# A change to a kernel

A Trainium2 kernel in raw Bass. Each change is traced through the code before it is run; then its result is given, and at the end why.

## The inputs

From the reference program:

~~~python
D_MODEL = 1024
BATCH = 1
SEQ = 2048
DEPTH = 2
DEC_BATCH = 1
DEC_SEQ = 64
PAST_LEN = 2048
F32 = jnp.float32
CHUNK = 64
Q_BLOCK = 128
EPS = 1e-6
N_EVEN = (DEPTH + 1) // 2
N_ODD = DEPTH // 2
H_A = 4
DK_A = 128
DV_A = 128
CONV_W = 4
H_B = 8
Q_LORA = 384
KV_LORA = 256
D_NOPE = 64
D_ROPE = 32
DV_B = 64
ROPE_THETA = 10000.0
H_C = 8
DK_C = 128
DV_C = 128
W_A = H_A * DV_A
W_B = H_B * DV_B
W_C = H_C * DV_C
QKV_A = H_A * (2 * DK_A + DV_A)
IN_E_SPLITS = (QKV_A, H_A, H_A, W_A, Q_LORA, KV_LORA + D_ROPE, W_B)
IN_E = QKV_A + 2 * H_A + W_A + Q_LORA + KV_LORA + D_ROPE + W_B
IN_O = 2 * H_C * DK_C + 2 * W_C
kernel_name = 'hybrid_streaming_gdn_mla_hgrn2_step'
_drawn_inputs = setup_inputs
def setup_inputs(seed: int = 0) -> dict:
    key = jax.random.key(seed)
    ks = jax.random.split(key, 32)
    D = D_MODEL
    def nrm(k, shape, s):
        return jax.random.normal(k, shape, F32) * s
    dt0 = jnp.exp(jax.random.uniform(ks[16], (N_EVEN, H_A), F32, math.log(1e-3), math.log(1e-1)))
    return {
        'x_prompt': nrm(ks[0], (BATCH, SEQ, D), 1.0),
        'x_sample': nrm(ks[1], (DEC_BATCH, DEC_SEQ, D), 1.0),
        'c_prompt': nrm(ks[2], (BATCH, D), 1.0),
        'c_sample': nrm(ks[3], (DEC_BATCH, D), 1.0),
        'cache_ckv': nrm(ks[4], (N_EVEN, DEC_BATCH, PAST_LEN, KV_LORA), 1.0),
        'cache_kr': nrm(ks[5], (N_EVEN, DEC_BATCH, PAST_LEN, D_ROPE), 1.0),
        'state_delta': nrm(ks[6], (N_EVEN, DEC_BATCH, H_A, DK_A, DV_A), 0.1),
        'state_conv': nrm(ks[7], (N_EVEN, DEC_BATCH, CONV_W - 1, QKV_A), 1.0),
        'state_hgrn': nrm(ks[8], (N_ODD, DEC_BATCH, H_C, DK_C, DV_C), 0.1),
        'w_ada': nrm(ks[9], (DEPTH, D, 3 * D), 0.5 * D ** -0.5),
        'b_ada': nrm(ks[10], (DEPTH, 3 * D), 0.01),
        'g_pre': 1.0 + nrm(ks[11], (DEPTH, D), 0.01),
        'g_post': 1.0 + nrm(ks[12], (DEPTH, D), 0.01),
        'w_in_e': nrm(ks[13], (N_EVEN, D, IN_E), D ** -0.5),
        'conv_w': nrm(ks[14], (N_EVEN, CONV_W, QKV_A), CONV_W ** -0.5),
        'a_log': jnp.log(jax.random.uniform(ks[15], (N_EVEN, H_A), F32, 1.0, 16.0)),
        'dt_bias': dt0 + jnp.log(-jnp.expm1(-dt0)),
        'g_norm_a': 1.0 + nrm(ks[17], (N_EVEN, DV_A), 0.01),
        'g_q': 1.0 + nrm(ks[18], (N_EVEN, Q_LORA), 0.01),
        'w_uq': nrm(ks[19], (N_EVEN, Q_LORA, H_B * (D_NOPE + D_ROPE)), Q_LORA ** -0.5),
        'g_kv': 1.0 + nrm(ks[20], (N_EVEN, KV_LORA), 0.01),
        'w_ukv': nrm(ks[21], (N_EVEN, KV_LORA, H_B * (D_NOPE + DV_B)), KV_LORA ** -0.5),
        'w_out_e': nrm(ks[22], (N_EVEN, W_A + W_B, D), (W_A + W_B) ** -0.5),
        'w_in_o': nrm(ks[23], (N_ODD, D, IN_O), D ** -0.5),
        'lb_logits': nrm(ks[24], (DEPTH, H_C * DK_C), 0.1),
        'g_norm_c': 1.0 + nrm(ks[25], (N_ODD, DV_C), 0.01),
        'w_out_o': nrm(ks[26], (N_ODD, W_C, D), W_C ** -0.5),
    }
def setup_inputs(seed=0):
    import zlib
    import numpy as np
    out = dict(_drawn_inputs(seed))
    spreads = {}
    factors = {'cache_ckv': 4.759,
     'cache_kr': 8.0,
     'state_hgrn': 33.696,
     'g_pre': 3.876,
     'g_post': 147.438,
     'g_norm_a': 200.0,
     'g_q': 48.417,
     'g_kv': 32.091,
     'g_norm_c': 200.0,
     'a_log': 2.97}
    for name, (base, spread) in spreads.items():
        noise = np.random.default_rng([zlib.crc32(name.encode()), seed]).standard_normal(out[name].shape)
        drawn = base * np.exp(spread * noise) if base else spread * noise
        out[name] = __import__('jax').numpy.asarray(drawn.astype(out[name].dtype))
    for name, factor in factors.items():
        out[name] = (out[name] * factor).astype(out[name].dtype)
    return out
~~~

## The kernel

This version passes the check below. Parts that the changes do not touch are left out, as marked.

~~~python
from contextlib import ExitStack
import concourse.bass as bass
from concourse import mybir
F32 = mybir.dt.float32
I32 = mybir.dt.int32
ALU = mybir.AluOpType
ACT = mybir.ActivationFunctionType
AX = mybir.AxisListType.X
P = 128
D = 1024
KD = D // P
SEQ = 2048
NT = SEQ // P
TILES = NT + 1
SAMPLE = NT
DEC = 64
CH = 64
PAST = 2048
EPS = 1e-6
HA, DK = 4, 128
QKV = 3 * HA * DK
NCT = QKV // P
HB, NOPE, ROPE, DV = 8, 64, 32, 64
HQ = NOPE + ROPE
QL, KL = 384, 256
# ... lines 26 to 33 left out
class Links:
    def __init__(self, eng, sem, per, tile):
        self.eng, self.sem, self.per, self.k = eng, sem, per, 0
        self.base = tile * per
    def did(self, ins):
        ins.then_inc(self.sem, 1)
        self.k += 1
        return self.k
    def need(self, k):
        self.eng.wait_ge(self.sem, self.base + k)
    def link(self, ins):
        self.need(self.did(ins))
    def end(self):
        assert self.k == self.per, self.k
def stage(nc, ctx):
    def sb(name, shape, dt=F32):
        return ctx.enter_context(nc.sbuf_tensor(name, shape, dt))
# ... lines 51 to 53 left out
    def sem(name):
        sems.append(nc.alloc_semaphore(name))
        return sems[-1]
# ... lines 57 to 77 left out
def last(t):
    return isinstance(t, int) and t == SAMPLE
def cond(t):
    return 1 if last(t) else 0
def modulation(nc, io, keep, w_even, even_in):
    with ExitStack() as ctx:
        sb, ps, sem = stage(nc, ctx)
# ... lines 85 to 87 left out
        rows = sb("rows", [2, 3 * D])
# ... lines 89 to 99 left out
        rows_out, turned = sem("m_rows_out"), sem("m_turned")
        silu = sem("m_silu")
        used = sem("m_used")
        link = sem("m_link")
# ... lines 104 to 165 left out
        def _(dve):
            ln = Links(dve, link, 11, 0)
# ... lines 168 to 231 left out
    S = {n: sem(f"{tag}_{n}") for n in ("x_ms", "x_rs", "xn", "xT", "hT_a", "hT_v")}
    S["x_in"] = [sem(f"{tag}_x_in0"), sem(f"{tag}_x_in1")]
    return S
def in_even(nc, io, keep, scr, w, w_in):
    with ExitStack() as ctx:
        sb, ps, sem = stage(nc, ctx)
# ... lines 238 to 240 left out
        xp = sb("a_xp", [P, NCT, P + 3])
# ... lines 242 to 245 left out
        kv = sb("a_kv", [P, KL + ROPE])
# ... lines 247 to 251 left out
        cw = sb("a_cw", [P, 4, NCT])
# ... lines 253 to 258 left out
        xps = [ps("a_x0"), ps("a_x1")]
        bank = [ps(f"a_p{i}") for i in range(6)]
        S = norm_sems(sem, "a")
        cs_in = [sem("a_cs_in0"), sem("a_cs_in1")]
        stored = [sem("a_stored0"), sem("a_stored1")]
        const_in = sem("a_const_in")
        proj, act_out, kv_out = sem("a_proj"), sem("a_act_out"), sem("a_kv_out")
        conv, silu_q, hist = sem("a_conv"), sem("a_silu_q"), sem("a_hist")
        lat_ms, lat_rs, lat = sem("a_lat_ms"), sem("a_lat_rs"), sem("a_lat")
        link, hist_in, hist_out = sem("a_link"), sem("a_hist_in"), sem("a_hist_out")
        dve_norm, pool_norm, pe_tr, act_hT, dve_hT = norm_transpose(0, keep, xt, xn, ms, rs, hT, xps, S)
        block = ctx.enter_context(nc.Block())
        STORES = 6
        OUTS = 6
        @block.sync
        def _(sp):
            def load(t, p):
                if last(t):
                    sp.dma_start(xt[0:DEC, p, :], io["x_sample"][0]).then_inc(S["x_in"][p], 16)
# ... lines 278 to 281 left out
            sp.dma_start(gq[:, :], io["g_q"][0:1, :].to_broadcast([P, QL])).then_inc(const_in, 16)
            sp.dma_start(gkv[:, :], io["g_kv"][0:1, :].to_broadcast([P, KL])).then_inc(const_in, 16)
            for j in range(4):
                sp.dma_start(cw[:, j, :], io["conv_w"][0, j].rearrange("(c p) -> p c", p=P), allow_slow_non_contiguous=True).then_inc(const_in, 16)
            def step(t, p, i):
# ... lines 287 to 292 left out
                sp.wait_ge(act_out, (t + 1) * OUTS)
# ... lines 294 to 305 left out
            for p in range(2):
                sp.wait_ge(stored[p], (TILES + 1 - p) // 2 * STORES * 16)
        @block.gpsimd
        def _(pool):
            def conv_rows(dst, at, cols):
                for j in range(3):
                    pool.dma_start(dst[0, 0, j].rearrange("(c p) -> p c", p=P), xp[:, :, at + j], allow_slow_non_contiguous=True).then_inc(cols, 16)
            def step(t, p, i):
                if isinstance(t, int) and t == NT - 1:
                    pool_norm(pool, t + 1)
                    pool.wait_ge(act_out, t * OUTS + 3)
                    conv_rows(io["p_conv"], P, hist_out)
                    pool.wait_ge(hist, NT)
                    for j in range(3):
                        pool.dma_start(xp[:, :, j], io["state_conv"][0, 0, j].rearrange("(c p) -> p c", p=P), allow_slow_non_contiguous=True).then_inc(hist_in, 16)
                elif last(t):
                    pool.wait_ge(act_out, t * OUTS + 3)
                    conv_rows(io["s_conv"], DEC, hist_out)
                else:
                    pool_norm(pool, t + 1)
                pool.wait_ge(lat_ms, t + 1)
                pool.tensor_tensor(rs2[:, :], ms2[:, :], keep["mhalf"][:, 0:2], ALU.pow).then_inc(lat_rs, 1)
            pool_norm(pool, 0)
            tiles_of(pool, step)
            pool.wait_ge(hist_out, 6 * 16)
        @block.scalar
        def _(act):
            def step(t, p, i):
                act.wait_ge(hist, t)
                if last(t):
                    act.wait_ge(hist_out, 3 * 16)
                for g in range(3):
                    act.wait_ge(proj, t * 7 + g + 1)
                    act.copy(xp[:, 4 * g:4 * g + 4, 3:], bank[g][:, :].rearrange("p (c t) -> p c t", c=4)).then_inc(act_out, 1)
                if not last(t):
                    act_hT(act, t + 1, 1 - p)
                act.wait_ge(proj, t * 7 + 4)
                act.wait_ge(stored[p], i * (STORES * 16))
                act.copy(ba[:, p, :], bank[3][:, 0:8])
                act.activation(z[:, p, 0:504], bank[3][:, 8:512], ACT.Silu).then_inc(act_out, 1)
                act.wait_ge(proj, t * 7 + 5)
                act.wait_ge(lat, t)
                act.activation(z[:, p, 504:512], bank[4][:, 0:8], ACT.Silu)
                act.copy(cq[:, :], bank[4][:, 8:392]).then_inc(act_out, 1)
                act.wait_ge(conv, t + 1)
                act.activation(cv[:, p, :, :], cv[:, p, :, :], ACT.Silu).then_inc(silu_q, 1)
                act.wait_ge(proj, t * 7 + 7)
                act.activation(z[:, p, 512:1024], bank[0][:, :], ACT.Silu).then_inc(act_out, 1)
            act.wait_ge(S["xT"], 1)
            act_hT(act, 0, 0)
            tiles_of(act, step)
        @block.tensor
        def _(pe):
            def step(t, p, i):
                pe.wait_ge(S["hT_a"], t + 1)
                pe.wait_ge(S["hT_v"], t + 1)
                pe.wait_ge(act_out, t * OUTS)
# ... lines 363 to 366 left out
                                           hT[:, p, k, :], start=k == 0, stop=k == KD - 1)
                    mm.then_inc(proj, 1)
                if not last(t):
                    pe_tr(pe, t + 1)
                for g, (a, b) in enumerate(EVEN_GROUPS):
                    dst = bank[0] if g == 3 else bank[3 + g]
                    if g == 2:
                        pe.wait_ge(kv_out, t)
                    if g == 3:
                        pe.wait_ge(act_out, t * OUTS + 1)
                    for k in range(KD):
                        mm = pe.matmul(dst[:, 0:b - a], hT[:, p, k, :], w[:, k, a:b], start=k == 0, stop=k == KD - 1)
# ... lines 379 to 383 left out
        def _(dve):
            def step(t, p, i):
                ln = Links(dve, link, 6, t)
                if not last(t):
                    dve_norm(dve, t + 1, 1 - p, i + p)
                dve.wait_ge(act_out, t * OUTS + 3)
# ... lines 390 to 423 left out
            dve.wait_ge(const_in, 6 * 16)
# ... lines 425 to 434 left out
def delta(nc, io, keep, scr):
    H = HA
    FIRST, LAST = (0, 1, 2), (3, 4)
    with ExitStack() as ctx:
        sb, ps, sem = stage(nc, ctx)
        sc = sb("d_sc", [P, 4, 3 * H, P])
        za = sb("d_za", [P, 2, H, P])
        gcB = sb("d_gcB", [P, 4, H, P])
# ... lines 443 to 449 stand in the diff
        EB, Dm, Em = sb("d_EB", [P, 4, H, P]), sb("d_Dm", [P, H, P]), sb("d_Em", [P, H, P])
        vb, kb, kd, qe, A, MT = (sb(f"d_{n}", [P, 4, H, P]) for n in ("vb", "kb", "kd", "qe", "A", "MT"))
        M, T0, U0, XI = sb("d_M", [P, H, P]), sb("d_T0", [P, H, P]), sb("d_U0", [P, H, P]), sb("d_XI", [P, 5, H, P])
        T, U = sb("d_T", [P, 2, H, P]), sb("d_U", [P, 2, H, P])
        wT, u, vn = sb("d_wT", [P, H, P]), sb("d_u", [P, H, P]), sb("d_vn", [P, H, P])
        St, o, oj = sb("d_S", [P, H, P]), sb("d_o", [P, H, P]), sb("d_oj", [P, H, P])
# ... lines 456 to 468 stand in the diff
        heads = lambda b: b[:, :].rearrange("p (h t) -> p h t", h=H)
        state = lambda ap: ap.rearrange("h d e -> d h e")
        over_tiles = lambda ap: ap.unsqueeze(1).to_broadcast([P, TILES, H])
        every = lambda ap: ap.rearrange("p t h -> p (t h)")
        valid = lambda t: 0 <= t < TILES
        STEPS = range(-3, TILES)
        @block.sync
        def _(sp):
            def load_qkv(t):
                sp.dma_start(sc[:, t % 4, :, :], scr["qkv"][t]).then_inc(q_in[t % 4], 16)
            def load_g(t):
                rows = scr["gc"][t * H:(t + 1) * H, :].rearrange("h t -> (h t)").unsqueeze(0).to_broadcast([P, H * P])
                sp.dma_start(flat(gcB[:, t % 4, :, :]), rows).then_inc(g_in[t % 4], 16)
# ... lines 482 to 492 stand in the diff
            sp.dma_start(scr["gc"], gcT[:, :]).then_inc(gc_out, 16)
            sp.wait_ge(gc_out, 16)
            for t in range(4):
                load_g(t)
            for t in STEPS:
                if valid(t + 7):
                    sp.wait_ge(R["qkvT"], t + 4)
                    load_qkv(t + 7)
                    sp.wait_ge(R["ex"], t + 4)
# ... lines 502 to 504 left out
                if valid(t + 2):
                    sp.wait_ge(R["og"], t + 1)
                    load_z(t + 2)
                if t == NT - 1:
                    sp.wait_ge(R["S"], 2 * NT)
                    sp.dma_start(state(io["p_delta"][0, 0]), St[:, :, :]).then_inc(state_out, 16)
                    sp.wait_ge(state_out, 16)
                    sp.dma_start(St[:, :, :], state(io["state_delta"][0, 0])).then_inc(state_in, 16)
                sp.wait_ge(R["oTc"], t + 1)
                sp.dma_start(scr["oa"][t], flat(oT[:, t % 2, :, :])).then_inc(stored[t % 2], 16)
                if last(t):
                    sp.wait_ge(R["S"], 2 * NT + 1)
                    sp.dma_start(state(io["s_delta"][0, 0]), St[:, :, :]).then_inc(state_out, 16)
            sp.wait_ge(state_out, 32)
            sp.wait_ge(stored[0], (TILES + 1) // 2 * 16)
            sp.wait_ge(stored[1], TILES // 2 * 16)
        @block.gpsimd
        def _(pool):
            for n in range(5):
                pool.tensor_copy(XI[:, n, :, :], over_heads(keep["ident"][:, :], H))
            pool.tensor_copy(T0[:, :, :], over_heads(keep["ident"][:, :], H))
            pool.tensor_copy(U0[:, :, :], over_heads(keep["ident"][:, :], H)).then_inc(R["ident"], 1)
            for t in STEPS:
                a = t + 3
                if valid(a):
                    pool.wait_ge(R["ssm"], a + 1)
                    pool.tensor_tensor(r8[:, a % 2, :], ss8[:, a % 2, :], keep["mhalf"][:, :], ALU.pow).then_inc(R["r8"], 1)
                if valid(t):
                    pool.wait_ge(R["osm"], t + 1)
# ... lines 534 to 557 stand in the diff
                v.then_inc(R["vb"], 1)
            def normed(a):
                act.wait_ge(R["r8"], a + 1)
                since(act, R["kbd"], a)
                for h in range(2 * H):
                    bank = (A0, A1)[h // H]
                    v = act.activation(qk[:, h, :], bank[:, h % H * P:(h % H + 1) * P], ACT.Copy, scale=r8[:, a % 2, h:h + 1])
                v.then_inc(R["qkn"], 1)
# ... lines 566 to 572 stand in the diff
                act.wait_ge(R["qkT"], a + 1)
                since(act, R["kk"], a)
                since(act, R["qe"], a)
                act.copy(flat(qkT[:, 0:H, :]), A0[:, :])
                act.copy(flat(qkT[:, H:2 * H, :]), A1[:, :]).then_inc(R["qkTc"], 1)
            def M_columns(a):
                act.wait_ge(R["MTt"], a + 1)
                act.copy(flat(MT[:, a % 4, :, :]), A1[:, :]).then_inc(R["MTc"], 1)
            def first(b, n):
                act.wait_ge(R["TU1"], 3 * b + n + 1)
                act.copy(flat(T[:, b % 2, :, :]), BT[:, :])
                act.copy(flat(U[:, b % 2, :, :]), BU[:, :]).then_inc(R["K1"], 1)
            def second(c, n):
                act.wait_ge(R["TU2"], 2 * c + n - 2)
                if n == 3:
                    act.copy(flat(T[:, c % 2, :, :]), BT[:, :])
                act.copy(flat(U[:, c % 2, :, :]), BU[:, :]).then_inc(R["K2"], 1)
            def solved(c):
                act.wait_ge(R["wu"], c + 1)
                since(act, R["vn"], 2 * c)
                act.copy(flat(wT[:, :, :]), BX[:, :]).then_inc(R["wTc"], 1)
                act.copy(flat(u[:, :, :]), BO[:, :]).then_inc(R["wuc"], 1)
            def out_squares(t):
                act.wait_ge(R["o_ps"], t + 1)
                for h in range(H):
                    v = act.activation(oj[:, h, :], BO[:, h * P:(h + 1) * P], ACT.Square, scale=float(P) ** -0.5, accum_out=os4[:, h:h + 1])
# ... lines 599 to 611 stand in the diff
                if valid(a):
                    values(a)
                if valid(c):
                    second(c, 3)
# ... lines 616 to 630 left out
                if valid(b):
                    first(b, 2)
                if valid(c):
                    solved(c)
# ... lines 635 to 649 stand in the diff
                since(pe, R["MTc"], a)
                for n, bank in enumerate((A0, A1, A2)):
# ... lines 652 to 657 stand in the diff
                    mm = pe.transpose((A0, A1)[h // H][:, h % H * P:(h % H + 1) * P], qk[:, h, :], ident[:, :])
                mm.then_inc(R["qkT"], 1)
            def products(a):
                pe.wait_ge(R["qkTc"], a + 1)
                pe.wait_ge(R["vb"], a + 1)
                for h in range(H):
                    pe.matmul(A2[:, h * P:(h + 1) * P], qkT[:, H + h, :], qkT[:, H + h, :], start=True, stop=True)
                    mm = pe.matmul(A0[:, h * P:(h + 1) * P], qkT[:, H + h, :], qkT[:, h, :], start=True, stop=True)
                mm.then_inc(R["kk"], 1)
            def M_columns(a):
                pe.wait_ge(R["M"], a + 1)
                for h in range(H):
                    mm = pe.transpose(A1[:, h * P:(h + 1) * P], M[:, h, :], ident[:, :])
                mm.then_inc(R["MTt"], 1)
# ... lines 672 to 717 left out
            def chunk(t, c):
# ... lines 719 to 721 left out
                else:
# ... lines 723 to 725 left out
                    if last(t):
                        pe.wait_ge(state_in, 16)
# ... lines 728 to 731 left out
                mm.then_inc(R["wS"], 1)
                for h in range(H):
                    pe.matmul(BO[lo:hi, h * P:(h + 1) * P], qe[:, t % 4, h, lo:hi], St[:, h, :], start=h == 0, stop=False, skip_group_check=True)
            def into_state(t, c):
                lo, hi = c * CH, (c + 1) * CH
                pe.wait_ge(R["vn"], 2 * t + c + 1)
# ... lines 738 to 741 left out
                mm.then_inc(R["kv"], 1)
            def within(t):
                pe.wait_ge(R["A"], t + 1)
                for h in range(H):
                    mm = pe.matmul(BO[:, h * P:(h + 1) * P], A[:, t % 4, h, :], vn[:, h, :], start=False, stop=h == H - 1, skip_group_check=True)
                mm.then_inc(R["o_ps"], 1)
            def out_columns(t):
                pe.wait_ge(R["og"], t + 1)
                pe.wait_ge(R["S"], 2 * t + (1 if last(t) else 2))
                for h in range(H):
                    mm = pe.transpose(BS[:, h * P:(h + 1) * P], o[:, h, :], ident[:, :])
# ... lines 753 to 759 stand in the diff
                if valid(t):
                    chunk(t, 0)
                if valid(b):
# ... lines 763 to 792 left out
                if valid(b):
                    TU_first(b, 2)
                if valid(c):
# ... lines 796 to 805 stand in the diff
                dve.wait_ge(R["e8"], 1)
                dve.tensor_scalar(u8[:, :, :], e8[:, :, :], 1.0, None, ALU.add).then_inc(R["u8"], 1)
                dve.wait_ge(R["u8"], 1)
                ln.link(dve.reciprocal(beta[:, :, :], u8[:, :, 0:H]))
                ln.link(dve.tensor_scalar(nbeta[:, :, :], beta[:, :, :], -1.0, None, ALU.mult))
                ln.link(dve.tensor_scalar(w4[:, :, :], u8[:, :, H:8], -1.0, None, ALU.add))
                ln.link(dve.tensor_tensor(w4[:, :, :], e8[:, :, H:8], w4[:, :, :], ALU.subtract))
                dve.wait_ge(R["ln"], 1)
# ... lines 814 to 844 stand in the diff
                dve.tensor_tensor(kb[:, a % 4, :, :], qk[:, H:2 * H, :], bc(bg[:, a, :], P), ALU.mult)
                dve.tensor_tensor(kd[:, a % 4, :, :], qk[:, H:2 * H, :], bc(ek[:, a, :], P), ALU.mult).then_inc(R["kbd"], 1)
            def grown(a):
                dve.wait_ge(R["qkTc"], a + 1)
                dve.wait_ge(R["ex"], a + 1)
                since(dve, R["o_ps"], a - 3)
                dve.tensor_tensor(qe[:, a % 4, :, :], qkT[:, 0:H, :], EB[:, a % 4, :, :], ALU.mult).then_inc(R["qe"], 1)
            def into(dst, mask, src, at, done):
                dve.memset(hold[:, at:at + 1], 0.0)
                dve.copy_predicated(dst, mask.bitcast(I32).unsqueeze(1).to_broadcast([P, H, P]), src).then_inc(done, 1)
            def inner(a):
                dve.wait_ge(R["kk"], a + 1)
# ... lines 857 to 859 left out
                v.then_inc(R["M"], 1)
            def within(a):
                dve.tensor_tensor(A[:, a % 4, :, :], heads(A0), Em[:, :, :], ALU.mult).then_inc(R["A"], 1)
            def pairs(a):
                dve.wait_ge(R["M"], a + 1)
# ... lines 865 to 877 left out
            def new_values(t, c):
                lo, hi = c * CH, (c + 1) * CH
                dve.wait_ge(R["wS"], 2 * t + c + 1)
                since(dve, R["o_ps"], t)
                dve.tensor_tensor(flat(vn[lo:hi, :, :]), flat(u[lo:hi, :, :]), BS[lo:hi, :], ALU.subtract).then_inc(R["vn"], 1)
            def update(t, c):
                if last(t) and c:
                    return
                dve.wait_ge(R["kv"], 2 * t + c + 1)
# ... lines 887 to 890 left out
            def mean(t):
                dve.wait_ge(R["osq"], t + 1)
                dve.tensor_scalar(os4[:, :], os4[:, :], EPS, None, ALU.add).then_inc(R["osm"], 1)
            def gated(t):
                dve.wait_ge(R["or"], t + 1)
                dve.wait_ge(z_in[t % 2], (t // 2 + 1) * 16)
                since(dve, R["oTt"], t)
                for h in range(H):
                    v = dve.scalar_tensor_tensor(out=o[:, h, :], in0=BO[:, h * P:(h + 1) * P], scalar=or4[:, h:h + 1], in1=za[:, t % 2, h, :],
                                                 op0=ALU.mult, op1=ALU.mult)
                v.then_inc(R["og"], 1)
            gates()
            for t in STEPS:
                a, b, c = t + 3, t + 2, t + 1
# ... lines 905 to 915 stand in the diff
                if valid(t):
                    update(t, 0)
                    new_values(t, 1)
# ... lines 919 to 939 left out
def keys(nc, io, keep, scr, kT, V, sample):
    G = 4
    tag = "ks" if sample else "kp"
    with ExitStack() as ctx:
        sb, ps, sem = stage(nc, ctx)
# ... lines 945 to 980 left out
        def _(pe):
            pe.wait_ge(w_in, 2 * 16)
            n = 0
            for g in range(N):
                p = g % 2
                tiles, rows = parts(g)
# ... lines 987 to 1013 left out
        def drain(eng, copy, odd, done):
            def f(g, n):
                tiles, rows = parts(g)
# ... lines 1017 to 1030 left out
        def _(act):
            f, n = drain(act, act.copy, 0, k_a), 0
            for g in range(N):
                tiles, rows = parts(g)
# ... lines 1035 to 1042 left out
        def _(dve):
            dve.memset(kr[:, :, :, 0:NOPE], 0.0).then_inc(zeroed, 1)
            f, n = drain(dve, dve.tensor_copy, 1, k_v), 0
            for g in range(N):
                tiles, rows = parts(g)
# ... lines 1048 to 1052 left out
def attention(nc, io, keep, scr, kT, V, sample):
# ... lines 1054 to 1056 left out
    with ExitStack() as ctx:
        sb, ps, sem0 = stage(nc, ctx)
        sem = lambda n: sem0(f"{tag}_{n}")
        wu = sb(f"{tag}_wu", [P, 3, HB * HQ])
# ... lines 1061 to 1083 left out
        parts, rot, sums, inv, g_r, gT, obT_r, init = (
            sem(n) for n in ("parts", "rot", "sums", "inv", "gate", "gateT", "obT", "init"))
        block = ctx.enter_context(nc.Block())
        scale = float(HQ) ** -0.5
        flat = sps[:, :, :].rearrange("p a b -> p (a b)")
# ... lines 1089 to 1113 left out
        after = lambda z: sizes[z.m + 1] if z.m + 1 < len(sizes) else None
# ... lines 1115 to 1159 left out
        def _(pe):
            pe.wait_ge(w_in, 3 * 16)
            ident = keep["ident"]
# ... lines 1163 to 1218 left out
            def products(z, j, b):
# ... lines 1220 to 1224 left out
                for i in range(4 * b, min(4 * b + 4, z.kt)):
                    rows = min(P, z.n - i * P)
# ... lines 1227 to 1325 left out
        def _(dve):
# ... lines 1327 to 1354 left out
            def gates(z):
                m = z.m
                dve.wait_ge(exp_r, z.exps(HB - 1))
                dve.tensor_reduce(l8[:, :], ls[:, m % 2, :, :], AX, ALU.add).then_inc(sums, 1)
                dve.wait_ge(sums, m + 1)
                dve.reciprocal(rc[:, :], l8[:, :]).then_inc(inv, 1)
                dve.wait_ge(inv, m + 1)
                dve.wait_ge(z_in[m % 2], (m // 2 + 1) * 16)
                dve.tensor_tensor(G[:, :].rearrange("p (h e) -> p h e", h=HB), zb[:, m % 2, :].rearrange("p (h e) -> p h e", h=HB),
                                  bc(rc[:, :], DV), ALU.mult).then_inc(g_r, 1)
# ... lines 1365 to 1393 left out
def gate_rows(nc, keep, layer, sb, sem, banks, gB, tag, dg=None):
    if dg is None:
        dg = sb(f"{tag}_dg", [P, 2 * KD, P])
    diag, rows, got = sem(f"{tag}_diag"), sem(f"{tag}_rows"), sem(f"{tag}_got")
# ... lines 1398 to 1400 left out
            u = dve.tensor_scalar(dg[:, n, :], keep["ident"][:, :], keep["gg"][:, layer, c, k:k + 1], None, ALU.mult)
# ... lines 1402 to 1419 left out
        sb, ps, sem = stage(nc, ctx)
# ... lines 1421 to 1498 left out
def in_odd(nc, io, keep, scr, w_ahead, ahead_in):
    with ExitStack() as ctx:
        sb, ps, sem = stage(nc, ctx)
# ... lines 1502 to 1513 left out
        xps = [ps("e_x0"), ps("e_x1")]
        bank = [ps(f"e_p{i}") for i in range(4)]
        S = norm_sems(sem, "e")
        w_in, proj, a_out, v_out, fg_r, k_r, lf_r, G_r, lk_r, Gk_r, hTr_r, init = (
# ... lines 1518 to 1521 left out
        flat = lambda b: b.rearrange("p h t -> p (h t)")
# ... lines 1523 to 1658 left out
def hgrn(nc, io, keep, scr):
    H = HC
    NL = len(LEVELS)
    with ExitStack() as ctx:
        sb, ps, sem = stage(nc, ctx)
# ... lines 1664 to 1667 left out
        gnT = sb("h_gnT", [P, 1])
        EG, ED = sb("h_EG", [P, H, P]), sb("h_ED", [P, 2, H])
        DL, EL, QLv = sb("h_DL", [P, 2, 2, 512]), sb("h_EL", [P, 2, 2, 512]), sb("h_QL", [P, 2, 512])
        A = sb("h_A", [P, 2, H, P])
        kdT, kd, qe = sb("h_kdT", [P, 2, H, P]), sb("h_kd", [P, H, P]), sb("h_qe", [P, 2, H, P])
        St = sb("h_S", [P, H, P])
# ... lines 1674 to 1681 left out
        R = {n: sem("h_" + n) for n in names}
# ... lines 1683 to 1685 left out
        x_in, const_in, state_out, state_in, init = (sem("h_" + n) for n in ("x_in", "const", "so", "si", "init"))
# ... lines 1687 to 1689 left out
        flat = lambda b: b.rearrange("p h t -> p (h t)")
# ... lines 1691 to 1773 left out
        def _(act):
# ... lines 1775 to 1779 left out
            def level(u, p, n):
# ... lines 1781 to 1784 left out
                else:
                    rows = EL[:, 0, 0, :].rearrange("p (j n a) -> p j n a", j=H // 2, a=2)
# ... lines 1787 to 1789 left out
            def between_halves(u, p):
# ... lines 1791 to 1793 left out
                for e in range(2):
                    rows = slice(e * CH, (e + 1) * CH)
# ... lines 1796 to 1802 left out
            def squares(t):
                act.wait_ge(R["o_ps"], t + 1)
                since(act, R["or"], t)
                for h in range(H):
                    a = act.activation(sqj[:, h, :], out_of(h), ACT.Square, scale=float(P) ** -0.5, accum_out=os8[:, h:h + 1])
                a.then_inc(R["sq"], 1)
# ... lines 1809 to 1854 left out
        def _(pe):
            pe_rows(pe)
            ident = keep["ident"]
# ... lines 1858 to 1968 left out
        def _(dve):
            dve.tensor_copy(IJ[:, 0, :], keep["ident"][:, :])
            dve.tensor_copy(IJ[:, 1, :], keep["ident"][:, ::-1]).then_inc(R["turn"], 1)
# ... lines 1972 to 1976 left out
                dve.tensor_copy(dst[:, 0], blocks(keep["levels"][:, n, :]))
# ... lines 1978 to 1982 left out
            def differences(u, p, n, i=None):
# ... lines 1984 to 1988 left out
                if n:
                    rows = DL[:, n % 2, 0, :].rearrange("p (j n a b) -> p j n a b", j=H // 2, a=2, b=b)
# ... lines 1991 to 2017 left out
                dve.tensor_tensor(qe[:, p, :, :], rq[:, p, 0, :, :], EG[:, :, :], ALU.mult).then_inc(R["qe"], 1)
# ... lines 2019 to 2130 left out
def program(nc, io):
    scr = {n: nc.dram_tensor("scr_" + n, list(s), F32, kind="Internal").ap() for n, s in (
# ... lines 2133 to 2135 left out
        keep = {n: ctx.enter_context(nc.sbuf_tensor("k_" + n, list(s), F32)) for n, s in (
            ("ident", (P, P)), ("cums", (P, P)), ("strict", (P, P)), ("blk", (P, P)), ("low1", (P, P)),
            ("levels", (P, 6, P)), ("ones", (P, P)), ("mhalf", (P, 8)), ("lb", (P, 2, KD)),
            ("mA", (P, 2, 2, KD)), ("mB", (P, 2, 2, KD)), ("gg", (P, 2, 2, KD)))}
        even = ExitStack()
        sb, _, sem = stage(nc, even)
# ... lines 2142 to 2160 left out
OUTS = (("y_prompt", (1, SEQ, D)), ("y_sample", (1, DEC, D)), ("p_delta", (1, 1, HA, DK, DK)), ("p_conv", (1, 1, 3, QKV)),
# ... lines 2162 to 2164 left out
def constants():
    import numpy as np
    a = np.arange(P)
    same = (a[:, None] // CH) == (a[None, :] // CH)
    levels = np.zeros((P, 6, P), np.float32)
# ... lines 2170 to 2193 left out
    io = {n: nc.dram_tensor(n, a.shape, F32, kind="ExternalInput").ap() for n, a in arrays.items()}
    for n, s in OUTS:
        io[n] = nc.dram_tensor(n, s, F32, kind="ExternalOutput").ap()
# ... lines 2197 to 2199 left out
~~~

## The check

Each version is built for the chip and then run in the instruction-level simulator with its race detector on. The run must end, and the outputs must be finite and agree with the reference within bounds. A version can fail by a data race, a semaphore race, a deadlock, NaN or inf, wrong values, a read of memory that it has not written, or a refusal by the build. The simulator fills memory that was never written with NaN and refuses most reads of bytes that still belong to an earlier tile.

## Change 1, to the kernel above

~~~diff
--- before.py
+++ after.py
@@ -443,7 +443,7 @@
         dtb, nea, gnT = sb("d_dtb", [P, H]), sb("d_nea", [P, H]), sb("d_gnT", [P, 1])
         ba, e8, u8 = (sb(f"d_{n}", [P, TILES, 8]) for n in ("ba", "e8", "u8"))
         xa, w4, l4, g, beta, nbeta, gc, tl, bg, ek = (sb(f"d_{n}", [P, TILES, H]) for n in ("xa", "w4", "l4", "g", "beta", "nbeta", "gc", "tl", "bg", "ek"))
-        gcT = sb("d_gcT", [TILES * H, P])
+        gcT, gx = sb("d_gcT", [TILES * H, P]), sb("d_gx", [P, H, P])
         lowT, maskD, maskE = sb("d_lowT", [P, 5, P]), sb("d_maskD", [P, P]), sb("d_maskE", [P, P])
         dk8, ss8, r8 = sb("d_dk8", [P, 8]), sb("d_ss8", [P, 2, 8]), sb("d_r8", [P, 2, 8])
         sqj, qk, qkT = sb("d_sqj", [P, 2 * H, P]), sb("d_qk", [P, 2 * H, P]), sb("d_qkT", [P, 2 * H, P])
@@ -456,13 +456,13 @@
         os4, or4 = sb("d_os4", [P, H]), sb("d_or4", [P, H])
         oT, hold = sb("d_oT", [P, 2, H, P]), sb("d_hold", [P, 8])
         A0, A1, A2, BX, BT, BU, BS, BO = (ps(f"d_b{i}") for i in range(8))
-        pe_names = "qkvT qkT kk MTt X1 X2 TU1 TU2 wu wS kv o_ps oTt gates lows"
+        pe_names = "qkvT qkT kk MTt X1 X2 TU1 TU2 wu wS kv o_ps oTt gates gcB0 lows"
         act_names = "ss qkn vb ex qkTc MTc K1 K2 wTc wuc osq oTc e8 ln expd gcTc"
-        dve_names = "ssm kbd DE qe M A T0 U0 C1 C2 vn S osm og x8 u8 g tl batch init"
+        dve_names = "ssm kbd DE qe M A T0 U0 C1 C2 vn S osm og x8 u8 g tl batch init lowT gx"
         R = {n: sem("d_" + n) for n in (pe_names + " " + act_names + " " + dve_names + " r8 or ident").split()}
         q_in, g_in = ([sem(f"d_{n}{i}") for i in range(4)] for n in ("q_in", "g_in"))
         z_in, stored = [sem("d_z0"), sem("d_z1")], [sem("d_st0"), sem("d_st1")]
-        const_in, ba_in, gc_out, state_out, state_in = (sem("d_" + n) for n in ("const", "ba_in", "gc_out", "s_out", "s_in"))
+        const_in, ba_in, gn_in, gc_out, state_out, state_in = (sem("d_" + n) for n in ("const", "ba_in", "gn_in", "gc_out", "s_out", "s_in"))
         link = sem("d_link")
         block = ctx.enter_context(nc.Block())
         flat = lambda b: b.rearrange("p h t -> p (h t)")
@@ -482,11 +482,11 @@
             def load_z(t):
                 sp.dma_start(flat(za[:, t % 2, :, :]), scr["z"][t, :, 0:H * P]).then_inc(z_in[t % 2], 16)
             sp.dma_start(ba[:, :, :], scr["ba"].rearrange("t p c -> p t c")).then_inc(ba_in, 16)
+            sp.dma_start(nea[:, :], io["a_log"][0:1, :].to_broadcast([P, H])).then_inc(const_in, 16)
             sp.dma_start(dtb[:, :], io["dt_bias"][0:1, :].to_broadcast([P, H])).then_inc(const_in, 16)
-            sp.dma_start(nea[:, :], io["a_log"][0:1, :].to_broadcast([P, H])).then_inc(const_in, 16)
-            sp.dma_start(gnT[:, :], io["g_norm_a"][0:1, :].rearrange("a p -> p a"), allow_slow_non_contiguous=True).then_inc(const_in, 16)
             for t in range(4):
                 load_qkv(t)
+            sp.dma_start(gnT[:, :], io["g_norm_a"][0:1, :].rearrange("a p -> p a"), allow_slow_non_contiguous=True).then_inc(gn_in, 16)
             load_z(0)
             load_z(1)
             sp.wait_ge(R["gcTc"], 1)
@@ -534,24 +534,25 @@
                     pool.tensor_tensor(or4[:, :], os4[:, :], keep["mhalf"][:, 0:H], ALU.pow).then_inc(R["or"], 1)
         @block.scalar
         def _(act):
-            def gates():
-                act.wait_ge(const_in, 48)
-                act.activation(nea[:, :], nea[:, :], ACT.Exp)
-                act.wait_ge(R["x8"], 1)
-                act.activation(e8[:, :, :], e8[:, :, :], ACT.Exp, scale=-1.0).then_inc(R["e8"], 1)
-                act.wait_ge(R["u8"], 1)
-                act.activation(l4[:, :, :], u8[:, :, H:8], ACT.Ln).then_inc(R["ln"], 1)
-                act.wait_ge(R["gates"], 1)
-                act.copy(gcT[:, :], BS[0:TILES * H, 0:P]).then_inc(R["gcTc"], 1)
-                act.wait_ge(R["tl"], 1)
-                act.activation(bg[:, :, :], gc[:, :, :], ACT.Exp)
-                act.activation(ek[:, :, :], tl[:, :, :], ACT.Exp).then_inc(R["expd"], 1)
             def squares(a):
                 act.wait_ge(R["qkvT"], a + 1)
                 for h in range(2 * H):
                     bank = (A0, A1)[h // H]
                     u_ = act.activation(sqj[:, h, :], bank[:, h % H * P:(h % H + 1) * P], ACT.Square, accum_out=ss8[:, a % 2, h:h + 1])
                 u_.then_inc(R["ss"], 1)
+            def gates():
+                act.wait_ge(const_in, 32)
+                act.activation(nea[:, :], nea[:, :], ACT.Exp)
+                act.wait_ge(R["x8"], 1)
+                act.activation(e8[:, :, :], e8[:, :, :], ACT.Exp, scale=-1.0).then_inc(R["e8"], 1)
+                act.wait_ge(R["u8"], 1)
+                act.activation(l4[:, :, :], u8[:, :, H:8], ACT.Ln).then_inc(R["ln"], 1)
+                squares(0)
+                act.wait_ge(R["gates"], 1)
+                act.copy(gcT[:, :], BS[0:TILES * H, 0:P]).then_inc(R["gcTc"], 1)
+                act.wait_ge(R["tl"], 1)
+                act.activation(bg[:, :, :], gc[:, :, :], ACT.Exp)
+                act.activation(ek[:, :, :], tl[:, :, :], ACT.Exp).then_inc(R["expd"], 1)
             def values(a):
                 for h in range(H):
                     v = act.activation(vb[:, a % 4, h, :], A2[:, h * P:(h + 1) * P], ACT.Copy, scale=beta[:, a, h:h + 1])
@@ -566,7 +567,7 @@
             def decays(a):
                 act.wait_ge(R["DE"], a + 1)
                 since(act, R["S"], 2 * (a - 3))
-                act.activation(flat(EB[:, a % 4, :, :]), flat(gcB[:, a % 4, :, :]), ACT.Exp)
+                act.activation(flat(EB[:, a % 4, :, :]), flat(gcB[:, a % 4, :, :]) if a else BO[:, :], ACT.Exp)
                 act.activation(flat(Dm[:, :, :]), flat(Dm[:, :, :]), ACT.Exp, scale=-1.0)
                 act.activation(flat(Em[:, :, :]), flat(Em[:, :, :]), ACT.Exp).then_inc(R["ex"], 1)
             def qk_columns(a):
@@ -599,13 +600,14 @@
                 v.then_inc(R["osq"], 1)
             def out_columns(t):
                 act.wait_ge(R["oTt"], t + 1)
+                act.wait_ge(gn_in, 16)
                 since(act, stored[t % 2], t // 2 * 16)
                 act.activation(flat(oT[:, t % 2, :, :]), BS[:, :], ACT.Copy, scale=gnT[:, 0:1]).then_inc(R["oTc"], 1)
             gates()
             act.wait_ge(R["batch"], 1)
             for t in STEPS:
                 a, b, c = t + 3, t + 2, t + 1
-                if valid(a):
+                if valid(a) and a:
                     squares(a)
                 if valid(b):
                     first(b, 0)
@@ -635,15 +637,6 @@
         @block.tensor
         def _(pe):
             ident, cums, blk = keep["ident"], keep["cums"], keep["blk"]
-            for n in range(5):
-                mm = pe.transpose((A0, A1)[n // 4][:, n % 4 * P:(n % 4 + 1) * P], keep["levels"][:, n + 1, :], ident[:, :])
-            mm.then_inc(R["lows"], 1)
-            pe.wait_ge(R["g"], 1)
-            pe.matmul(BT[:, 0:TILES * H], cums[:, :], every(g[:, :, :]), start=True, stop=True)
-            pe.matmul(BU[:, 0:TILES * H], blk[:, :], every(g[:, :, :]), start=True, stop=True)
-            pe.matmul(BS[0:TILES * H, 0:P], every(g[:, :, :]), cums[:, :], start=True, stop=True).then_inc(R["gates"], 1)
-            pe.wait_ge(R["init"], 1)
-            pe.wait_ge(R["gcTc"], 1)
             def columns(a):
                 pe.wait_ge(q_in[a % 4], (a // 4 + 1) * 16)
                 since(pe, R["A"], a)
@@ -652,6 +645,22 @@
                     for h in range(H):
                         mm = pe.transpose(bank[:, h * P:(h + 1) * P], sc[:, a % 4, n * H + h, :], ident[:, :])
                 mm.then_inc(R["qkvT"], 1)
+            for n in range(5):
+                mm = pe.transpose((BX, BO)[n // 4][:, n % 4 * P:(n % 4 + 1) * P], keep["levels"][:, n + 1, :], ident[:, :])
+            mm.then_inc(R["lows"], 1)
+            columns(0)
+            pe.wait_ge(R["g"], 1)
+            pe.matmul(BT[:, 0:TILES * H], cums[:, :], every(g[:, :, :]), start=True, stop=True)
+            pe.matmul(BU[:, 0:TILES * H], blk[:, :], every(g[:, :, :]), start=True, stop=True)
+            pe.matmul(BS[0:TILES * H, 0:P], every(g[:, :, :]), cums[:, :], start=True, stop=True).then_inc(R["gates"], 1)
+            pe.wait_ge(R["lowT"], 1)
+            pe.wait_ge(R["gx"], 1)
+            for h in range(H):
+                mm = pe.matmul(BO[:, h * P:(h + 1) * P], gx[:, h, :], cums[:, :], start=True, stop=True)
+            mm.then_inc(R["gcB0"], 1)
+            pe.wait_ge(R["init"], 1)
+            pe.wait_ge(R["gcTc"], 1)
+            pe.wait_ge(R["tl"], 1)
             def qk_columns(a):
                 pe.wait_ge(R["qkn"], a + 1)
                 for h in range(2 * H):
@@ -753,7 +762,7 @@
                 mm.then_inc(R["oTt"], 1)
             for t in STEPS:
                 a, b, c = t + 3, t + 2, t + 1
-                if valid(a):
+                if valid(a) and a:
                     columns(a)
                 if valid(b):
                     X_first(b, 0)
@@ -796,10 +805,34 @@
                     solve(c)
         @block.vector
         def _(dve):
+            def roots(a):
+                dve.wait_ge(R["ss"], a + 1)
+                dve.scalar_tensor_tensor(out=ss8[:, a % 2, :], in0=ss8[:, a % 2, :], scalar=EPS, in1=dk8[:, :], op0=ALU.add, op1=ALU.mult).then_inc(R["ssm"], 1)
+            def exponents(a):
+                rows = gcB[:, a % 4, :, :] if a else heads(BO)
+                if a:
+                    dve.wait_ge(g_in[a % 4], (a // 4 + 1) * 16)
+                else:
+                    dve.wait_ge(R["gcB0"], 1)
+                    dve.wait_ge(R["tl"], 1)
+                for h in range(H):
+                    dve.scalar_tensor_tensor(out=Dm[:, h, :], in0=rows[:, h, :], scalar=gc[:, a, h:h + 1], in1=maskD[:, :], op0=ALU.subtract, op1=ALU.max)
+                    v = dve.scalar_tensor_tensor(out=Em[:, h, :], in0=rows[:, h, :], scalar=gc[:, a, h:h + 1], in1=maskE[:, :], op0=ALU.subtract, op1=ALU.min)
+                v.then_inc(R["DE"], 1)
             def gates():
-                ln = Links(dve, link, 10, 0)
+                ln = Links(dve, link, 8, 0)
+                dve.tensor_scalar(maskD[:, :], keep["strict"][:, :], -1.0, -1.0e4, ALU.add, ALU.mult)
+                dve.tensor_scalar(maskE[:, :], keep["cums"][:, :], -1.0, 1.0e4, ALU.add, ALU.mult)
+                dve.memset(dk8[:, 0:H], float(DK))
+                dve.memset(dk8[:, H:8], 1.0)
+                dve.memset(St[:, :, :], 0.0).then_inc(R["init"], 1)
+                dve.wait_ge(R["lows"], 1)
+                dve.tensor_copy(lowT[:, 0:4, :], BX[:, :].rearrange("p (n t) -> p n t", t=P))
+                dve.tensor_copy(lowT[:, 4, :], BO[:, 0:P]).then_inc(R["lowT"], 1)
+                dve.wait_ge(R["init"], 1)
+                dve.wait_ge(R["lowT"], 1)
                 dve.wait_ge(ba_in, 16)
-                dve.wait_ge(const_in, 48)
+                dve.wait_ge(const_in, 32)
                 dve.tensor_copy(e8[:, :, 0:H], ba[:, :, 0:H])
                 ln.link(dve.tensor_tensor(xa[:, :, :], ba[:, :, H:8], over_tiles(dtb[:, :]), ALU.add))
                 dve.scalar_tensor_tensor(out=e8[:, :, H:8], in0=xa[:, :, :], scalar=-1.0, in1=xa[:, :, :], op0=ALU.mult, op1=ALU.max).then_inc(R["x8"], 1)
@@ -814,31 +847,17 @@
                 ln.link(dve.tensor_tensor(w4[:, :, :], w4[:, :, :], l4[:, :, :], ALU.add))
                 ln.link(dve.scalar_tensor_tensor(out=w4[:, :, :], in0=xa[:, :, :], scalar=0.0, in1=w4[:, :, :], op0=ALU.max, op1=ALU.add))
                 dve.scalar_tensor_tensor(out=g[:, :, :], in0=w4[:, :, :], scalar=-1.0, in1=over_tiles(nea[:, :]), op0=ALU.mult, op1=ALU.mult).then_inc(R["g"], 1)
+                dve.wait_ge(R["g"], 1)
+                dve.tensor_copy(gx[:, :, :], g[:, 0, :].unsqueeze(2).to_broadcast([P, H, P])).then_inc(R["gx"], 1)
                 dve.wait_ge(R["gates"], 1)
                 ln.link(dve.tensor_copy(every(gc[:, :, :]), BT[:, 0:TILES * H]))
                 dve.tensor_tensor(every(tl[:, :, :]), BU[:, 0:TILES * H], every(gc[:, :, :]), ALU.subtract).then_inc(R["tl"], 1)
-                dve.wait_ge(R["lows"], 1)
-                ln.link(dve.tensor_copy(lowT[:, 0:4, :], A0[:, :].rearrange("p (n t) -> p n t", t=P)))
-                ln.link(dve.tensor_copy(lowT[:, 4, :], A1[:, 0:P]))
-                dve.tensor_scalar(maskD[:, :], keep["strict"][:, :], -1.0, -1.0e4, ALU.add, ALU.mult)
-                dve.tensor_scalar(maskE[:, :], keep["cums"][:, :], -1.0, 1.0e4, ALU.add, ALU.mult)
-                dve.memset(dk8[:, 0:H], float(DK))
-                dve.memset(dk8[:, H:8], 1.0)
-                dve.memset(St[:, :, :], 0.0).then_inc(R["init"], 1)
-                dve.wait_ge(R["init"], 1)
+                roots(0)
+                exponents(0)
                 dve.wait_ge(R["ident"], 1)
                 dve.wait_ge(R["expd"], 1)
                 ln.end()
                 dve.tensor_tensor(bg[:, :, :], beta[:, :, :], bg[:, :, :], ALU.mult).then_inc(R["batch"], 1)
-            def roots(a):
-                dve.wait_ge(R["ss"], a + 1)
-                dve.scalar_tensor_tensor(out=ss8[:, a % 2, :], in0=ss8[:, a % 2, :], scalar=EPS, in1=dk8[:, :], op0=ALU.add, op1=ALU.mult).then_inc(R["ssm"], 1)
-            def exponents(a):
-                dve.wait_ge(g_in[a % 4], (a // 4 + 1) * 16)
-                for h in range(H):
-                    dve.scalar_tensor_tensor(out=Dm[:, h, :], in0=gcB[:, a % 4, h, :], scalar=gc[:, a, h:h + 1], in1=maskD[:, :], op0=ALU.subtract, op1=ALU.max)
-                    v = dve.scalar_tensor_tensor(out=Em[:, h, :], in0=gcB[:, a % 4, h, :], scalar=gc[:, a, h:h + 1], in1=maskE[:, :], op0=ALU.subtract, op1=ALU.min)
-                v.then_inc(R["DE"], 1)
             def keys_scaled(a):
                 dve.wait_ge(R["qkn"], a + 1)
                 since(dve, R["kv"], 2 * (a - 3))
@@ -905,11 +924,11 @@
                 if valid(b):
                     pairs_T(b)
                     first(b, 0)
-                if valid(a):
+                if valid(a) and a:
                     roots(a)
                 if valid(t):
                     new_values(t, 0)
-                if valid(a):
+                if valid(a) and a:
                     exponents(a)
                 if valid(c):
                     second(c, 3)
~~~

### Trace

1. Hunks in order.
 - Adds SBUF `gx` [P,4,P], 2 KiB per partition.
 - Adds semaphores `gcB0`, `lowT`, `gx`, `gn_in`.
 - SP: `nea` and `dtb` stay on `const_in`; `gnT` moves to `gn_in`, after `load_qkv(0..3)`.
 - ACT: `squares` is defined earlier; `gates` waits `const_in` 32 and calls `squares(0)` after `Ln`.
 - ACT `decays(0)` reads bank `BO` instead of `gcB` slot 0.
 - ACT `out_columns` waits `gn_in`; the loop skips `squares` for a=0.
 - PE: levels are transposed into `BX`/`BO` instead of `A0`/`A1`; `columns(0)` is hoisted; four matmuls from `gx` fill `BO`; waits on `lowT`, `gx` and `tl` are added; the loop skips `columns(0)`.
 - DVE: `roots` and `exponents` move up, `exponents(0)` reads `BO`, masks and `lowT` come first, link count is 8, `gx` is produced, `roots(0)` and `exponents(0)` are hoisted, and the loop skips them.

2. Link count. Remaining links: `xa`, `beta`, `nbeta`, `w4` add, `w4` subtract, `w4`+`l4`, `w4` max, `gc`: eight. The old ten had two `lowT` copies more. `Links(dve, link, 8, 0)` and `ln.end()` agree.

3. Constants. `const_in` receives 16+16=32, and both waiters ask for 32, the full total. Is `gnT` read early? Its reader is `out_columns`, behind `act.wait_ge(gn_in, 16)`, which is the only increment. Closed.

4. Startup deadlock?
 - PE sends `lows`, waits `q_in[0]` at 16, sends `qkvT`=1, then waits `g`.
 - DVE passes `init`, `lows`, `lowT`, `ba_in` and `const_in`, then sends `x8`.
 - ACT answers `e8`, then after `u8` sends `ln`, runs `squares(0)` on `qkvT`≥1, sends `ss`=1 and waits `gates`.
 - DVE sends `g` and `gx`. PE sends `gates`; with `lowT`=1 and `gx`=1 it sends `gcB0`.
 - DVE sends `tl`; `roots(0)` needs `ss`≥1 and `exponents(0)` needs `gcB0`≥1, both arriving. ACT sends `gcTc` and `expd` independently of `DE`, so `batch` follows. No cycle.

5. Banks at startup. The `lowT` copies read `BX` and `BO`; PE's next write to `BO` follows `pe.wait_ge(R["lowT"], 1)`. Meanwhile `BT`, `BU` and `BS` are written, which are other banks. ACT reads `A0`/`A1` after `qkvT`. DVE reads `BT`/`BU` after `gates`; later PE use is behind the new `tl` wait. `BS` is released by `gcTc`. In `BO`, DVE reads first, then `DE`=1 lets ACT read. The next `BO` writer is the solve of c=0, one of whose operands descends from `M`, and DVE's `grown(0)` waits `ex`≥1. The printed producer chain therefore passes ACT's read.

6. Values. Does the matmul reproduce the broadcast row? `gx[p,h,m]=g[p,0,h]`, so each `BO` row m holds the sum over p of `g[p,0,h]*cums[p,t]`. `gcT` row h, from `every(g)` as lhsT and `cums` as rhs, is the same sum. Each matmul has start=True on separate columns; the Trainium skill's PSUM page says that start clears bits, not data, so four single-shot groups coexist. Shapes are [P,512] against `flat(EB[:,0])` and [P,P] per head. One PSUM tensor input per DVE instruction is legal.

7. Initialised reads on DVE. `dk8`, `maskD`, `maskE` precede the `init` increment, and DVE waits `init` before using them. `gc` is linked. `gx` reads `g` after `dve.wait_ge(R["g"], 1)`. `ss8` slot 0 comes from ACT before `ss`=1. Nothing is unwritten.

8. What did the branch for a=0 lose? The old `exponents(0)` ran `dve.wait_ge(g_in[0], 16)`. The new one runs only `gcB0` and `tl`. SP still runs `for t in range(4): load_g(t)`, so `load_g(0)` still writes `gcB[:, 0]` and adds 16 to `g_in[0]`. The transfer has no reader now, but it remains a writer. Which wait orders its completion before slot 0 is filled again?

9. First SP trip, t=-3: `valid(4)` holds, SP waits `qkvT`≥1, issues `load_qkv(4)`, then waits `ex`≥1. That wait guards the reuse of `gcB` slot 0 for tile 4; the fill itself is in the unprinted lines. Formerly `ex`=1 implied `DE`=1, which implied `g_in[0]`≥16, so `load_g(0)` had landed. Now `ex`=1 descends from `DE`=1, from `gcB0`, `tl` and `gc`, none from `g_in[0]`. `DE`=1 can even arrive before `load_g(0)` is issued, because SP first does the DRAM round trip through `gc_out`.

10. Do other waits cover it? `q_in` and `qkvT` concern `sc`. `batch` descends from `expd`, not `gcB`. `gc_out` covers only the store to `scr["gc"]`. `exponents(1)` waits `g_in[1]`, but only after the `DE`=1 from which `ex`=1 descends. Does the shared SP queue order the two loads? The Trainium skill's DMA page says two DMAs on one engine or queue start in order but writes are unordered until the completion semaphore is waited on. The printed code has no such wait, so two writes of `gcB[:, 0]` may overlap.

11. Count for tile 4: `exponents(4)` waits `g_in[0]`≥32, which needs both loads' full increments, so no partial sum passes it. For tile 8, `ex`≥5 implies that wait. Slots 1, 2 and 3 keep theirs: `exponents(1)` waits `g_in[1]`≥16. Only the first reuse of slot 0 is exposed.

12. Weighing: arithmetic, bank ownership, link count and progress all hold. The remaining fault is the missing completion edge from `load_g(0)` to the slot's next load, present on every schedule as an absent ordering even if the data usually land in order. Lines after the `ex` wait are left out and could in principle hold an edge; nothing printed does. The forecast is a data race on `gcB` slot 0, tempered by how the detector treats two DMAs of one queue.

Verdict before the run: it fails with a data race (chance of passing: 35 in 100).

### Result

The version failed with a data race.

~~~text
RaceCondition: Single-core race (core 0)
WRITE(d_gcB) without proper synchronization with prior op WRITE(d_gcB) that updates d_g_in0 to 16, but this WRITE only waited on d_g_in0 >= 0. Both are SDMA packets (numbered per (queue, engine) ring, over the whole run, in the order their producers registered them): prior is packets on HWDGE queue of SP (qSPDynamicHW) engines 0,1,2,3,4,5,6,7,8,9,10,11,12,13,14,15 (#177 on engine 0); current is packets on HWDGE queue of SP (qSPDynamicHW) engines 0,1,2,3,4,5,6,7,8,9,10,11,12,13,14,15 (#182 on engine 0): same ring (engine 0), but no packet from #177 up to (not including) #182 carries DMB or WB,  [cut]
Prior Instruction I-2023 :  SP DMACopy wait:S[d_gc_out]>=16 out=[dt.float32@d_gcB_set:[[2048, 128], [1, 512]]] in=[dt.float32@scr_gc_set:[[0, 128], [1, 512]]] queue=qSPDynamicHW mode=Copy oob_is_err=True cce_op=AluOpType.bypass single_packet=False ant_dge_precooked=True  update:S[d_g_in0]+=16
Current Instruction I-2030 :  SP DMACopy wait:S[d_ex]>=1 out=[dt.float32@d_gcB_set:[[2048, 128], [1, 512]]] in=[dt.float32@scr_gc_set+2048:[[0, 128], [1, 512]]] queue=qSPDynamicHW mode=Copy oob_is_err=True cce_op=AluOpType.bypass single_packet=False ant_dge_precooked=True  update:S[d_g_in0]+=16
~~~

## Trying a fix

Steps 8 to 10 found this: I-2023 is `load_g(0)`, #177 on engine 0, and I-2030 is slot 0's next load, #182, waiting only `S[d_ex]>=1` and d_g_in0 >= 0. SP must count the first 16 before refilling `gcB` slot 0. The message is cut.

~~~diff
--- before.py
+++ after.py
@@ -500,4 +500,6 @@
                     load_qkv(t + 7)
                     sp.wait_ge(R["ex"], t + 4)
+                    if t == -3:
+                        sp.wait_ge(g_in[0], 16)
                     load_g(t + 7)
                 if t < 0:
~~~

SP now sees all 16 increments of `load_g(0)` before it issues slot 0's second load, so the two writes are ordered. No count changes: `exponents(4)` still asks for 32. The awaited load is already issued by SP and needs nothing later, so no deadlock arises. `exponents(0)` still avoids the DRAM round trip, and slots 1 to 3 keep their waits. The remaining risk is a second fault in the new bank use that this race hid. Chance of passing: 88 in 100.

The patched version passed the check.

The run confirms that slot 0's refill is now ordered behind `load_g(0)`, and no hidden second fault showed; the patched version was not run on a chip. The patch cures the fault: SP holds the refill until the first load's full count, with all counts unchanged. The unread load is still issued, and on the first trip SP's later loads stand behind its completion.

## Why change 1 failed

The deciding rule is in the Trainium skill's DMA page: the same queue or engine does not order two DMAs' writes; the ordering that a kernel's author has is a wait on the first one's completion semaphore, which may reach the issuing engine through other engines' semaphores. Before the change, `exponents(0)` held that wait, and SP reached the refill through `DE` and `ex`. `exponents(4)` proves that both loads landed, not which landed last, so a chip could keep tile 0's row for tile 4 (not run).

The trace in hindsight. The forecast of the trace was right, and steps 8 to 10 decided the case. Step 9 left the refill line unseen; I-2030 confirms it as tile 4, since its source offset 2048 is 4·4·128. The doubt in step 12 about "how the detector treats two DMAs of one queue" is settled: it objects to a write after an earlier write on the same ring where no packet from the first up to the second carries DMB or WB and no wait, direct or through other engines' semaphores, has shown the issuing engine the first one's completion. Step 5 leaned on left-out PE and DVE lines for the next write of `BO`; the message does not test that, but the patched version keeps the `BO` path and passed.

To carry over. When a consumer of a loaded slot is switched to another source, check whether its removed DMA wait also ordered the slot's refill, and whether the now unread load is still issued.
